# A change to a kernel

A Trainium2 kernel in Tile for eight cores. Each change is traced through the code before it is run; then its result is given, and at the end why.

## The inputs

From the reference program:

~~~python
D_MODEL = 2048
BATCH = 1
SEQ = 512
DEPTH = 1
D_MIX = D_MODEL
D_CONV = D_MIX // 2
CONV_WIDTH = 3
N_HEADS = 8
HEAD_DIM = 128
D_ATTN = N_HEADS * HEAD_DIM
N_KV_HEADS = 2
GQA_GROUP = N_HEADS // N_KV_HEADS
D_KV = N_KV_HEADS * HEAD_DIM
N_BRANCH = 3
CMP_LEN = 32
CMP_STRIDE = 16
CMP_HIDDEN = 256
SLC_LEN = 64
N_SLC = 16
WINDOW = 512
Q_BLOCK = 128
ROPE_THETA = 10000.0
D_FF = 4 * D_MODEL
EPS = 1e-6
FORCE_BONUS = 1e4
D_IN = 3 * D_CONV + D_ATTN + 2 * N_BRANCH * D_KV + N_BRANCH * N_HEADS
kernel_name = "hybrid_shortconv_nsa_adaln_block"
_drawn_inputs = setup_float32
def setup_float32(seed: int = 0) -> dict:
    key = jax.random.key(0)
    ks = jax.random.split(key, 24)
    f32 = jnp.float32
    def nrm(k, shape, s):
        return jax.random.normal(k, shape, f32) * s
    L = DEPTH
    return {
        "x": nrm(ks[0], (BATCH, SEQ, D_MODEL), 1.0),
        "c": nrm(ks[1], (BATCH, D_MODEL), 1.0),
        "w_ada": nrm(ks[2], (L, D_MODEL, 6 * D_MODEL), 0.5 * D_MODEL ** -0.5),
        "b_ada": nrm(ks[3], (L, 6 * D_MODEL), 0.02),
        "norm1_g": 1.0 + nrm(ks[4], (L, D_MODEL), 0.02),
        "w_in": nrm(ks[5], (L, D_MODEL, D_IN), D_MODEL ** -0.5),
        "conv_w": nrm(ks[6], (L, CONV_WIDTH, D_CONV), CONV_WIDTH ** -0.5),
        "conv_b": nrm(ks[7], (L, D_CONV), 0.02),
        "cmp_pe_k": nrm(ks[8], (L, CMP_LEN, HEAD_DIM), 0.1),
        "cmp_pe_v": nrm(ks[9], (L, CMP_LEN, HEAD_DIM), 0.1),
        "cmp_w1_k": nrm(ks[10], (L, CMP_LEN * HEAD_DIM, CMP_HIDDEN), (CMP_LEN * HEAD_DIM) ** -0.5),
        "cmp_w2_k": nrm(ks[11], (L, CMP_HIDDEN, HEAD_DIM), CMP_HIDDEN ** -0.5),
        "cmp_w1_v": nrm(ks[12], (L, CMP_LEN * HEAD_DIM, CMP_HIDDEN), (CMP_LEN * HEAD_DIM) ** -0.5),
        "cmp_w2_v": nrm(ks[13], (L, CMP_HIDDEN, HEAD_DIM), CMP_HIDDEN ** -0.5),
        "gnorm_conv_g": 1.0 + nrm(ks[14], (L, D_CONV), 0.02),
        "gnorm_attn_g": 1.0 + nrm(ks[15], (L, D_ATTN), 0.02),
        "w_out": nrm(ks[16], (L, D_MIX, D_MODEL), D_MIX ** -0.5),
        "norm2_g": 1.0 + nrm(ks[17], (L, D_MODEL), 0.02),
        "w_ff1": nrm(ks[18], (L, D_MODEL, D_FF), D_MODEL ** -0.5),
        "w_ff2": nrm(ks[19], (L, D_FF, D_MODEL), D_FF ** -0.5),
        "normf_g": 1.0 + nrm(ks[20], (D_MODEL,), 0.02),
    }
def setup_float32(seed=0):
    import zlib
    import numpy as np
    out = dict(_drawn_inputs(seed))
    spreads = {}
    factors = {'norm1_g': 7.133,
     'conv_b': 191.53,
     'cmp_pe_k': 8.0,
     'cmp_pe_v': 13.234,
     'gnorm_conv_g': 112.316,
     'gnorm_attn_g': 109.901,
     'norm2_g': 18.091,
     'normf_g': 24.011}
    for name, (base, spread) in spreads.items():
        noise = np.random.default_rng([zlib.crc32(name.encode()), seed]).standard_normal(out[name].shape)
        drawn = base * np.exp(spread * noise) if base else spread * noise
        out[name] = __import__('jax').numpy.asarray(drawn.astype(out[name].dtype))
    for name, factor in factors.items():
        out[name] = (out[name] * factor).astype(out[name].dtype)
    return out
def setup_inputs():
    return {k: jnp.asarray(v).astype(jnp.bfloat16) for k, v in setup_float32(0).items()}
~~~

## The kernel

This version passes the check below. Parts that the changes do not touch are left out, as marked.

~~~python
import numpy as np
import ml_dtypes
import concourse.bass as bass
from concourse import mybir
BF = mybir.dt.bfloat16
F32 = mybir.dt.float32
FP = mybir.dt.float16
ALU = mybir.AluOpType
ACT = mybir.ActivationFunctionType
AX = mybir.AxisListType
EPS = 1e-6
ALL = [list(range(8))]
EIGHT = ("core_a", "core_b", "hbm")
def input_shard_spec():
    return {
        "norm1_g": (None, EIGHT),
        "norm2_g": (None, EIGHT),
        "conv_w": (None, None, EIGHT),
        "conv_b": (None, EIGHT),
        "gnorm_conv_g": (None, EIGHT),
        "gnorm_attn_g": (None, EIGHT),
        "normf_g": (EIGHT,),
# ... lines 23 to 47 left out
def kernel(tc, ins, outs):
    nc = tc.nc
    V, S, G, P, SP = nc.vector, nc.scalar, nc.gpsimd, nc.tensor, nc.sync
    out = outs[0]
    ET = mybir.EngineType
# ... lines 53 to 62 left out
    pidV = V.partition_id()
    chain = []
    def wload(o, i, depth=3):
        ins_ = SP.dma_start(out=o, in_=i)
        if len(chain) >= depth:
            tc.add_manual_dep(
                ins_.ins,
                chain[-depth].ins.name,
                mybir.DependencyInfo(mybir.DependencyClass.Sync, mybir.DependencyReason.DATA),
                reason="dma depth",
            )
        chain.append(ins_)
        return ins_
    pending = []
    def fill(ns):
        t = 0
        while pending and t < ns:
            try:
                t += next(pending[0])
            except StopIteration:
                pending.pop(0)
    def drain(gen):
        if gen in pending:
            while pending[0] is not gen:
                fill(1)
            while pending and pending[0] is gen:
                fill(1)
# ... lines 90 to 93 left out
    ):
        def ps(tag, shape, dt=F32):
            n = {"mm": 2, "s": 3, "t": 2, "o": 1}[tag]
            return PS.tile(shape, dt, tag=tag, bufs=n, name="ps_" + tag)
        ident = K.tile([128, 128], BF, name="ident")
        idf = K.tile([128, 128], F32, name="idf")
        cc = K.tile([128, 2], F32, name="cc")
        mhalf = K.tile([128, 4], F32, name="mhalf")
        ones = K.tile([128, 1], BF, name="ones")
        wff1 = K.tile([128, 16, 1024], BF, name="wff1")
        vec = K.tile([128, 40], F32, name="vec")
        xo = K.tile([128, 4, 256], BF, name="xo")
        g12 = K.tile([128, 2, 256], BF, name="g12")
        nfB = K.tile([128, 256], F32, name="nfB")
        m2 = K.tile([128, 4], F32, name="m2")
        x1 = K.tile([128, 4, 256], F32, name="x1")
        e1 = K.tile([128, 8, 4], F32, name="e1")
        h2p = [K.tile([128, 259], BF, name=f"h2p{c}") for c in range(4)]
        x1b = [K.tile([128, 256], BF, name=f"x1b{c}") for c in range(4)]
        jk2 = K.tile([128, 256], BF, name="jk2")
        V.memset(mhalf[:], -0.5)
        V.memset(ones[:], 1.0)
        def rsq(o, ss, scale, tmp):
            V.tensor_scalar(out=tmp, in0=ss, scalar1=scale, scalar2=EPS, op0=ALU.mult, op1=ALU.add)
            G.tensor_tensor(out=o, in0=tmp, in1=mhalf[:, 0 : o.shape[-1]], op=ALU.pow)
        with tc.sbuf_pool(name="early", bufs=1) as E, tc.sbuf_pool(name="wk", bufs=2) as W:
            tab = E.tile([128, 1280], FP, name="tab")
            msk = E.tile([128, 640], BF, name="msk")
# ... lines 122 to 125 left out
            ycA = E.tile([128, 8, 516], BF, name="ycA")
            yaA = [E.tile([128, 8, 129], BF, name=f"yaA{c}") for c in range(4)]
            wgA = E.tile([128, 8, 48], BF, name="wgA")
            kvA = E.tile([128, 8, 512], FP, name="kvA")
            hidA = E.tile([128, 8, 62], F32, name="hidA")
# ... lines 131 to 138 left out
            def ag(o, i, pat="R p f -> S p R f", a2a=False):
                s = sem.pop(0)
                kw = dict(rearrange=pat) if a2a else dict(repeat=pat)
                inc = cc1.remote_dma_broadcast_einops(o, i, remote_sem=s, **kw)
                cc1.wait_inc(s, inc, acquire=[o])
            crow = E.tile([16, 128], BF, name="crow")
            rows1 = E.tile([14, 128], BF, name="rows1")
            rows2 = E.tile([26, 128], BF, name="rows2")
            ada1 = E.tile([128, 16, 2, 256], BF, tag="b16", bufs=2, name="ada")
            x = E.tile([128, 4, 2048], BF, tag="b16", bufs=2, name="x")
# ... lines 149 to 153 left out
            for h in range(2):
                S.dma_start(out=rows1[6 * h : 6 * h + 6, :], in_=bsrc[h, bass.ds(pidA, 1), :, :])
            def xload(c):
                wload(x[:, c, :], ins["x"][0, c * 128 : (c + 1) * 128, :])
            xload(0)
            pidS = SP.partition_id()
            def ada_load(t, js):
                for kh in range(2):
                    for n, j in enumerate(js):
                        wload(
                            t[:, 8 * kh : 8 * kh + 8, n, :],
                            asrc[:, 8 * kh : 8 * kh + 8, j, bass.ds(pidS * 256, 256)],
                        )
            ada_load(ada1, [0, 1])
            for c in (1, 2, 3):
                xload(c)
            wsrc = ins["w_in"][0, :, :].rearrange("(k p) n -> p k n", p=128)
            wkv = E.tile([128, 16, 256], BF, tag="w8", bufs=2, name="wkv")
# ... lines 172 to 176 left out
            wgp = E.tile([128, 2, 24], BF, name="wgp")
# ... lines 178 to 181 left out
            wqc = [E.tile([128, 16, 128], BF, tag="wqc", bufs=4, name=f"wqc{n}") for n in range(4)]
# ... lines 183 to 185 left out
            def either(out_, k_, v_):
                a_ = SP.dma_start(out=out_, in_=k_, cond=isk)
                b_ = SP.dma_start(out=out_, in_=v_, cond=isv)
                tc.declare_no_dep(b_.ins, a_.ins, reason="only one of the two runs")
            either(rows2[8:24, :], ins["cmp_pe_k"][0, :, :], ins["cmp_pe_v"][0, :, :])
            cw1 = E.tile([128, 16, 256], BF, tag="w8", bufs=2, name="cw1")
# ... lines 192 to 199 left out
            for n, off in ((1, 1024), (2, 2048)):
                for kh in range(2):
# ... lines 202 to 204 left out
                    )
            SP.dma_start(out=msk[:], in_=d_msk[:, 0:640])
            cw2 = E.tile([128, 2, 2, 128], BF, name="cw2")
            for n, nm in enumerate(("cmp_w2_k", "cmp_w2_v")):
                SP.dma_start(out=cw2[:, n, :, :], in_=ins[nm][0, :, :].rearrange("(t p) n -> p t n", p=128))
# ... lines 210 to 213 left out
            ada2 = E.tile([128, 16, 2, 256], BF, tag="b16", bufs=2, name="ada2")
            ada_load(ada2, [2, 5])
            wout = E.tile([128, 16, 256], BF, tag="w8", bufs=2, name="wout")
# ... lines 217 to 219 left out
            ada3 = E.tile([128, 16, 2, 256], BF, tag="b16", bufs=2, name="ada3")
# ... lines 221 to 231 left out
            cT = E.tile([128, 16], F32, name="cT")
            V.tensor_copy(cT[:], pc[:])
            th = E.tile([128, 16], F32, name="th")
            S.activation(th[:], cT[:], ACT.Tanh, scale=0.5)
            V.tensor_scalar(out=th[:], in0=th[:], scalar1=0.5, scalar2=0.5, op0=ALU.mult, op1=ALU.add)
            sc = E.tile([128, 16], FP, name="sc")
# ... lines 238 to 242 left out
            def b_of(j):
                return vec[:, j : j + 7 : 6]
            def gemv(t, pg):
                for kt in range(16):
                    for n in range(2):
                        for h in range(2):
                            P.matmul(
                                pg[:, 2 * n + h : 2 * n + h + 1],
                                lhsT=t[:, kt, n, h * 128 : (h + 1) * 128], rhs=sc[:, kt : kt + 1],
                                start=(kt == 0 and n == 0 and h == 0), stop=(kt == 15 and n == 1 and h == 1),
                            )
                            yield 33
            hT = K.tile([128, 16, 512], FP, tag="hT", name="hT")
            rr = [W.tile([128, 1], F32, bufs=4, name="r") for _ in range(4)]
            xs = {}
            def xsq(c):
                sa = W.tile([128, 1], F32, name="sa")
                sb = W.tile([128, 1], F32, name="sb")
                jk = E.tile([128, 2, 1024], BF, tag="jkz", name="jk")
                S.activation(jk[:, 0, :], x[:, c, 0:1024], ACT.Square, accum_out=sa[:])
                V.scalar_tensor_tensor(
                    out=jk[:, 1, :], in0=x[:, c, 1024:2048], scalar=1.0, in1=x[:, c, 1024:2048],
                    op0=ALU.mult, op1=ALU.mult, accum_out=sb[:],
                )
                tmp = W.tile([128, 1], F32, name="tmp")
                V.tensor_scalar(out=tmp[:], in0=sb[:], scalar1=sa[:], scalar2=None, op0=ALU.add)
                rsq(rr[c][:], tmp[:], 1.0 / 2048, tmp[:])
            def xdg(c):
                dg = W.tile([128, 128], FP, name="dg")
                V.tensor_scalar(out=dg[:], in0=ident[:], scalar1=rr[c][:], scalar2=None, op0=ALU.mult)
                return dg
            def xtrans(c, dg):
                for kq in range(4):
                    pt = ps("mm" if kq % 2 else "s", [128, 4, 128])
                    for k in range(4):
                        kt = 4 * kq + k
                        P.matmul(
                            pt[:, k, :], lhsT=x[:, c, kt * 128 : (kt + 1) * 128], rhs=dg[:],
                            start=True, stop=True,
                        )
                    dst = hT[:, 4 * kq : 4 * kq + 4, c * 128 : (c + 1) * 128]
                    if kq % 2 == 0:
                        S.copy(dst, pt[:])
                    else:
                        V.tensor_copy(dst, pt[:])
            xsq(0)
            xtrans(0, xdg(0))
            pg = ps("t", [128, 4])
            for _ in gemv(ada1, pg):
                pass
            e1p = E.tile([128, 4], F32, name="e1p")
            t1 = E.tile([128, 2], F32, name="t1")
            V.tensor_tensor(out=e1p[:, 2:4], in0=pg[:, 0:2], in1=b_of(0), op=ALU.add)
            V.tensor_tensor(out=t1[:], in0=pg[:, 2:4], in1=b_of(1), op=ALU.add)
            V.scalar_tensor_tensor(
                out=e1p[:, 0:2], in0=t1[:], scalar=1.0, in1=vec[:, 12:14], op0=ALU.add, op1=ALU.mult
            )
            ag(e1[:], e1p[:])
            S.dma_start(out=rows2[0:2, :], in_=ins["norm2_g"][0, :].rearrange("(k p) -> k p", p=128))
            S.dma_start(out=rows2[2:5, :], in_=ins["conv_w"][0, :, :])
            xsq(1)
            xsq(2)
            xtrans(1, xdg(1))
            xsq(3)
            xtrans(2, xdg(2))
            xtrans(3, xdg(3))
# ... lines 309 to 325 left out
            ckv = E.tile([128, 512], FP, tag="c1", name="ckv")
            skv = E.tile([128, 512], FP, tag="c2", name="skv")
# ... lines 328 to 330 left out
            def projg(w, pm):
                for kt in range(16):
                    P.matmul(pm[:], lhsT=w(kt), rhs=hT[:, kt, :], start=(kt == 0), stop=(kt == 15))
                    yield 263
            def steps(g, n=1000):
                for _ in range(n):
                    if next(g, None) is None:
                        return
            def rope1(pm, scale):
                u = W.tile([128, 512], FP, name="u")
                S.activation(u[:], pm[:], ACT.Copy, scale=scale)
                return u
            def rope2(u, co, si, dst):
                pr = ps("t", [128, 512])
                P.matmul(pr[:], lhsT=rotM, rhs=u[:], start=True, stop=True)
                a = W.tile([128, 512], FP, bufs=1, name="ra")
                b = W.tile([128, 512], FP, bufs=1, name="rb")
                V.tensor_tensor(out=a[:], in0=u[:], in1=co, op=ALU.mult)
                V.tensor_tensor(out=b[:], in0=pr[:], in1=si, op=ALU.mult)
                return V.tensor_tensor(out=dst, in0=a[:], in1=b[:], op=ALU.add)
            kvS = E.tile([128, 8, 512], FP, name="kvS")
# ... lines 352 to 362 left out
            pmq = ps("mm", [128, 512])
            gq = projg(lambda kt: wqc[0][:, kt, :], pmq)
            steps(gq, 5)
            kvdone = rope2(u1_, ckv[:], skv[:], kvS[:, 4, :])
            V.tensor_copy(kvS[:, 5:7, :], kvS[:, 4:5, :].to_broadcast([128, 2, 512]))
            S.copy(kvS[:, 7, :], kvS[:, 4, :])
            ag(kvA[:], kvS[:], "R p S f -> S p R f", a2a=True)
            tc.add_manual_dep(
                wb_[0].ins, kvdone.ins.name,
                mybir.DependencyInfo(mybir.DependencyClass.Sync, mybir.DependencyReason.DATA),
                reason="exchange first",
            )
            steps(gq)
            uq = rope1(pmq, 128.0 ** -0.5)
            pv2 = ps("t", [128, 26], BF)
            P.transpose(pv2[:], rows2[:], ident[0:26, 0:26])
            V.tensor_copy(vec[:, 14:40], pv2[:])
            kvc = E.tile([128, 3, 512], FP, name="kvc")
            V.memset(kvc[:, 2, :], 0.0)
            for g in range(2):
                V.tensor_copy(kvc[:, g, 0:496], kvS[:, 4 * g, bass.ds((pidV % 2) * 16, 496)])
            V.tensor_copy(kvc[:, 2, 0:16], vec[:, 22:38])
            wg = E.tile([128, 16, 3], BF, name="wg")
            V.tensor_copy(wg[:], wgA[:].rearrange("p r (h n) -> p (r h) n", h=2)[:, :, bass.ds(pidV * 3, 3)])
            hidS = E.tile([128, 8, 62], F32, name="hidS")
            qT = E.tile([128, 512], FP, name="qT")
            phs = []
            for t in range(2):
# ... lines 391 to 398 left out
                pec = E.tile([128, 1], F32, name=f"pec{t}")
# ... lines 400 to 415 left out
            gate = E.tile([128, 4, 3], F32, name="gate")
            S.activation(gate[:], pgt[:], ACT.Tanh, scale=0.5)
            V.tensor_scalar(out=gate[:], in0=gate[:], scalar1=0.5, scalar2=0.5, op0=ALU.mult, op1=ALU.add)
            vm = E.tile([128, 1], F32, name="vm")
            V.tensor_scalar(out=vm[:], in0=cmpb[:, 0, 0:1], scalar1=0.0, scalar2=None, op0=ALU.is_ge)
            V.tensor_tensor(out=gate[:, 0, 0:1], in0=gate[:, 0, 0:1], in1=vm[:], op=ALU.mult)
            ycp = E.tile([128, 516], BF, name="ycp")
            def conv():
                pm = ps("mm", [128, 512])
                yield from projg(lambda kt: wqc[1][:, kt, :], pm)
                ucs = E.tile([128, 512], BF, tag="c1", name="ucs")
# ... lines 427 to 429 left out
                vpad = E.tile([128, 514], BF, tag="c2", name="vpad")
                V.memset(vpad[:, 0:2], 0.0)
                V.tensor_tensor(out=vpad[:, 2:514], in0=pm[:], in1=ucs[:], op=ALU.mult)
                z = E.tile([128, 512], F32, tag="jkz", name="z")
                V.tensor_scalar(
                    out=z[:], in0=vpad[:, 2:514], scalar1=vec[:, 18:19], scalar2=vec[:, 19:20],
                    op0=ALU.mult, op1=ALU.add,
                )
# ... lines 438 to 447 left out
                ysq = E.tile([128, 512], BF, tag="c1", name="ysq")
# ... lines 449 to 451 left out
            def conv_end():
                yield from ()
                pq = ps("t", [128, 4])
                for c in range(4):
                    P.matmul(
                        pq[:, c : c + 1], lhsT=conv.ysq[:, c * 128 : (c + 1) * 128], rhs=ones[:],
                        start=True, stop=True,
                    )
                V.tensor_copy(ycp[:, 512:516], pq[:])
                ag(ycA[:], ycp[:])
            def mod_g():
                pg = ps("t", [128, 4])
                yield from gemv(ada2, pg)
                gcol = E.tile([128, 6], FP, name="gcol")
# ... lines 466 to 485 left out
            def mod_n2():
                pg = ps("t", [128, 4])
                yield from gemv(ada3, pg)
                V.tensor_tensor(out=m2[:, 2:4], in0=pg[:, 0:2], in1=b_of(3), op=ALU.add)
                t2 = E.tile([128, 2], F32, name="t2")
                V.tensor_tensor(out=t2[:], in0=pg[:, 2:4], in1=b_of(4), op=ALU.add)
                V.scalar_tensor_tensor(
                    out=m2[:, 0:2], in0=t2[:], scalar=1.0, in1=vec[:, 14:16], op0=ALU.add, op1=ALU.mult
                )
            g_conv, g_cend, g_mg, g_n2 = conv(), conv_end(), mod_g(), mod_n2()
            pending += [g_conv]
            kcT = E.tile([128, 128], FP, name="kcT")
            vcm = E.tile([128, 128], FP, name="vcm")
            Gt = E.tile([128, 2, 2, 128], FP, name="Gt")
            def gelu():
                hx = E.tile([128, 2, 62], F32, name="hx")
                ha = E.tile([128, 2, 62], F32, name="ha")
                hb = E.tile([128, 2, 62], F32, name="hb")
                V.tensor_tensor(out=hx[:], in0=hidA[:, 0:4:2, :], in1=hidA[:, 1:4:2, :], op=ALU.add)
                V.tensor_tensor(out=ha[:], in0=hx[:], in1=hx[:], op=ALU.mult)
                V.tensor_scalar(out=ha[:], in0=ha[:], scalar1=0.044715, scalar2=1.0, op0=ALU.mult, op1=ALU.add)
                V.tensor_tensor(out=ha[:], in0=ha[:], in1=hx[:], op=ALU.mult)
                S.activation(hb[:], ha[:], ACT.Tanh, scale=0.7978845608028654)
                V.tensor_scalar(out=hb[:], in0=hb[:], scalar1=0.5, scalar2=0.5, op0=ALU.mult, op1=ALU.add)
                V.memset(Gt[:], 0.0)
                V.tensor_tensor(
                    out=Gt[:, :, :, 0:31], in0=hb[:].rearrange("p k (t j) -> p k t j", t=2),
                    in1=hx[:].rearrange("p k (t j) -> p k t j", t=2), op=ALU.mult,
                )
            def cmp2():
                pk = ps("t", [128, 2, 128])
                for t in range(2):
                    P.matmul(pk[:, 0, :], lhsT=cw2[:, 0, t, :], rhs=Gt[:, 0, t, :], start=(t == 0), stop=(t == 1))
                for t in range(2):
                    P.matmul(pk[:, 1, :], lhsT=Gt[:, 1, t, :], rhs=cw2[:, 1, t, :], start=(t == 0), stop=(t == 1))
                V.tensor_copy(kcT[:], pk[:, 0, :])
                S.copy(vcm[:], pk[:, 1, :])
            kT = {1: kvA[:, 4, :], 2: kvA[:, 6, :]}
            vN = {}
            for b, sl in ((1, 5), (2, 7)):
                vN[b] = E.tile([128, 4, 128], FP, name=f"vN{b}")
            def vtrans():
                for b, sl in ((1, 5), (2, 7)):
                    pt = ps("t", [128, 4, 128], FP)
                    for kb in range(4):
                        P.transpose(pt[:, kb, :], kvA[:, sl, kb * 128 : (kb + 1) * 128], identF)
                    S.copy(vN[b][:], pt[:])
            st = [dict() for _ in range(4)]
            ptc = E.tile([128, 4, 128], BF, name="ptc")
            def a_s(c):
                n = (c + 1) * 128
                d = st[c]
                qc = qT[:, c * 128 : (c + 1) * 128]
                d["nm"] = W.tile([128, 2], F32, name="nm")
                d["rs"] = W.tile([128, 2], F32, name="rs")
                d["p"] = {}
                for b in (1, 2):
                    sp = ps("s", [128, n])
                    if n > 128:
                        P.matmul(sp[:, 0 : n - 128], lhsT=qc, rhs=kT[b][:, 0 : n - 128], start=True, stop=True)
                    P.matmul(sp[:, n - 128 : n], lhsT=qc, rhs=kT[b][:, n - 128 : n], start=True, stop=False)
                    P.matmul(sp[:, n - 128 : n], lhsT=ident[:], rhs=causal, start=False, stop=True)
                    V.tensor_reduce(out=d["nm"][:, b - 1 : b], in_=sp[:], axis=AX.X, op=ALU.max, negate=True)
                    pb = W.tile([128, n], BF, tag=f"pb{b}", name=f"pb{b}")
                    S.activation(
                        pb[:], sp[:], ACT.Exp, bias=d["nm"][:, b - 1 : b], accum_out=d["rs"][:, b - 1 : b]
                    )
                    d["p"][b] = pb
            def a_d(c):
                d = st[c]
                V.reciprocal(d["rs"][:], d["rs"][:])
                V.tensor_tensor(out=d["rs"][:], in0=d["rs"][:], in1=gate[:, c, 1:3], op=ALU.mult)
                d["dg"] = {}
                for b in (1, 2):
                    dg = W.tile([128, 128], BF, tag="dgw", bufs=4, name="dgw")
                    G.tensor_scalar(
                        out=dg[:], in0=ident[:], scalar1=d["rs"][:, b - 1 : b], scalar2=None, op0=ALU.mult
                    )
                    d["dg"][b] = dg
            def a_t(c):
                d = st[c]
                d["pt"] = {}
                for b in (1, 2):
                    pt = ps("t", [128, (c + 1) * 128])
                    for kb in range(c + 1):
                        P.matmul(
                            pt[:, kb * 128 : (kb + 1) * 128], lhsT=d["p"][b][:, kb * 128 : (kb + 1) * 128],
                            rhs=d["dg"][b][:], start=True, stop=True,
                        )
                    pts = E.tile([128, (c + 1) * 128], BF, name=f"pts{c}{b}")
                    if b == 1:
                        V.tensor_copy(pts[:], pt[:])
                    else:
                        S.copy(pts[:], pt[:])
                    d["pt"][b] = pts
            cm = {}
            def x_s():
                sp = ps("s", [128, 4, 128])
                for c in range(4):
                    P.matmul(
                        sp[:, c, :], lhsT=qT[:, c * 128 : (c + 1) * 128], rhs=kcT[:], start=True, stop=False
                    )
                    P.matmul(sp[:, c, :], lhsT=ident[:], rhs=cmpb[:, c, :], start=False, stop=True)
                nm = E.tile([128, 4], F32, name="nmc")
                rs = E.tile([128, 4], F32, name="rsc")
                V.tensor_reduce(out=nm[:], in_=sp[:], axis=AX.X, op=ALU.max, negate=True)
                pc_ = E.tile([128, 4, 128], BF, name="pcmp")
                for c in range(4):
                    S.activation(
                        pc_[:, c, :], sp[:, c, :], ACT.Exp, bias=nm[:, c : c + 1], accum_out=rs[:, c : c + 1]
                    )
                cm["p"], cm["rs"] = pc_, rs
            def x_d():
                rs = cm["rs"]
                V.reciprocal(rs[:], rs[:])
                V.tensor_tensor(out=rs[:], in0=rs[:], in1=gate[:, :, 0], op=ALU.mult)
                cm["dg"] = []
                for c in range(4):
                    dg = W.tile([128, 128], BF, tag="dgc", bufs=4, name="dgc")
                    G.tensor_scalar(out=dg[:], in0=ident[:], scalar1=rs[:, c : c + 1], scalar2=None, op0=ALU.mult)
                    cm["dg"].append(dg)
            def x_t():
                pt = ps("t", [128, 4, 128])
                for c in range(4):
                    P.matmul(pt[:, c, :], lhsT=cm["p"][:, c, :], rhs=cm["dg"][c][:], start=True, stop=True)
                S.copy(ptc[:], pt[:])
            def a_o(c):
                d = st[c]
                po = ps("o", [128, 128])
                P.matmul(po[:], lhsT=vcm[:], rhs=ptc[:, c, :], start=True, stop=False)
                for b in (1, 2):
                    for kb in range(c + 1):
                        P.matmul(
                            po[:], lhsT=vN[b][:, kb, :], rhs=d["pt"][b][:, kb * 128 : (kb + 1) * 128],
                            start=False, stop=(b == 2 and kb == c),
                        )
                d["yap"] = W.tile([128, 129], BF, name="yap")
                d["sq"] = W.tile([128, 128], BF, name="sq")
                S.activation(d["sq"][:], po[:], ACT.Square)
                V.tensor_scalar(
                    out=d["yap"][:, 0:128], in0=po[:], scalar1=vec[:, 21:22], scalar2=None, op0=ALU.mult
                )
            def a_q(c):
                d = st[c]
                pq = ps("o", [128, 1])
                P.matmul(pq[:], lhsT=d["sq"][:], rhs=ones[:], start=True, stop=True)
                V.tensor_copy(d["yap"][:, 128:129], pq[:])
                ag(yaA[c][:], d["yap"][:])
            fill(1500)
            vtrans()
            a_s(0)
            fill(1000)
            a_s(1)
            gelu()
            a_d(0)
            fill(1000)
            cmp2()
            a_t(0)
            fill(700)
            a_s(2)
            a_d(1)
            x_s()
            fill(1200)
            a_t(1)
            fill(800)
            a_d(2)
            a_s(3)
            x_d()
            fill(800)
            a_t(2)
            fill(800)
            x_t()
            a_d(3)
            fill(700)
            a_o(0)
            a_t(3)
            a_q(0)
            a_o(1)
            fill(500)
            a_q(1)
            a_o(2)
            drain(g_conv)
            pending += [g_mg]
            a_q(2)
            a_o(3)
            fill(900)
            steps(g_cend)
            a_q(3)
            drain(g_mg)
            ctx1.__exit__(None, None, None)
            h2T = K.tile([128, 4, 8, 259], BF, tag="hT", name="h2T")
# ... lines 677 to 679 left out
            rc = E.tile([128, 4], F32, name="rc")
            sc4 = E.tile([128, 4], F32, name="sc4")
            tc4 = E.tile([128, 4], F32, name="tc4")
            def o_c(c):
                pw = ps("mm" if c < 2 else "s", [128, 2, 256])
                for R in range(8):
                    P.matmul(
                        pw[:, 0, :], lhsT=ycA[:, R, c * 128 : (c + 1) * 128], rhs=wout[:, R, :],
                        start=(R == 0), stop=(R == 7),
                    )
                u1 = W.tile([128, 256], F32, name="u1")
                st[c]["u1"] = u1
                st[c]["pw"] = pw
            def o_a(c):
                d = st[c]
                pw, u1 = d["pw"], d["u1"]
                for R in range(8):
                    P.matmul(
                        pw[:, 1, :], lhsT=yaA[c][:, R, 0:128], rhs=wout[:, 8 + R, :],
                        start=(R == 0), stop=(R == 7),
                    )
                V.scalar_tensor_tensor(
                    out=u1[:], in0=pw[:, 0, :], scalar=rc[:, c : c + 1], in1=xo[:, c, :], op0=ALU.mult, op1=ALU.add
                )
                V.scalar_tensor_tensor(
                    out=x1b[c][:], in0=pw[:, 1, :], scalar=ra[:, c : c + 1], in1=u1[:], op0=ALU.mult, op1=ALU.add
                )
                with nc.allow_low_precision(reason="partial sum of squares travels as bf16"):
                    S.activation(jk2[:], x1b[c][:], ACT.Square, accum_out=h2p[c][:, 258:259])
                S.copy(h2p[c][:, 128:258:129], m2[:, 2:4])
            def o_x(c):
                d = st[c]
                V.scalar_tensor_tensor(
                    out=x1[:, c, :], in0=d["pw"][:, 1, :], scalar=ra[:, c : c + 1], in1=d["u1"][:],
                    op0=ALU.mult, op1=ALU.add,
                )
            def o_t(c):
                px = ps("t", [128, 2, 128], BF)
                for h in range(2):
                    P.transpose(px[:, h, :], x1b[c][:, h * 128 : (h + 1) * 128], ident[:])
                V.tensor_scalar(
                    out=h2p[c][:, 0:128], in0=px[:, 0, :], scalar1=m2[:, 0:1], scalar2=None, op0=ALU.mult,
                )
                S.activation(h2p[c][:, 129:257], px[:, 1, :], ACT.Copy, scale=m2[:, 1:2])
                ag(h2T[:, c, :, :], h2p[c][:])
            ra = E.tile([128, 4], F32, name="ra1")
            sa4 = E.tile([128, 4], F32, name="sa4")
            ta4 = E.tile([128, 4], F32, name="ta4")
# ... lines 728 to 731 left out
            def ra_of(c):
                V.tensor_reduce(
                    out=sa4[:, c : c + 1], in_=yaA[c][:, :, 128:129].rearrange("p r c -> p c r"),
                    axis=AX.X, op=ALU.add,
                )
                rsq(ra[:, c : c + 1], sa4[:, c : c + 1], 1.0 / 1024, ta4[:, c : c + 1])
# ... lines 738 to 740 left out
            steps(g_n2)
            o_a(0)
            o_c(1)
            o_t(0)
            o_x(0)
            o_a(1)
            o_c(2)
            o_t(1)
            o_x(1)
# ... lines 750 to 752 left out
            o_x(2)
            o_a(3)
# ... lines 755 to 757 left out
        with tc.sbuf_pool(name="late", bufs=1) as L, tc.sbuf_pool(name="wk2", bufs=2) as W:
            wff2 = L.tile([128, 64, 256], BF, name="wff2")
# ... lines 760 to 762 left out
            aT = [L.tile([128, 8, 8, 256], BF, name=f"aT{h}") for h in range(2)]
            fA = [L.tile([128, 8, 257], BF, name=f"fA{c}") for c in range(4)]
            r2B = L.tile([128, 4, 128], F32, name="r2B")
            shw = L.tile([128, 8], F32, name="shw")
            with tc.collective(
                replica_groups=ALL, shared_outs=[t[:] for t in aT] + [t[:] for t in fA], sems=12
            ) as cc1:
                sem = list(cc1.sems)
                def ag2(o, i, pat):
                    s = sem.pop(0)
                    inc = cc1.remote_dma_broadcast_einops(o, i, remote_sem=s, repeat=pat)
                    cc1.wait_inc(s, inc, acquire=[o])
                def r2_of(hf):
                    s2 = W.tile([128, 2], F32, name="s2")
                    r2 = W.tile([128, 2], F32, name="r2")
                    V.tensor_reduce(
                        out=s2[:], in_=h2T[:, 2 * hf : 2 * hf + 2, :, 258], axis=AX.X, op=ALU.add
                    )
                    rsq(r2[:], s2[:], 1.0 / 2048, s2[:])
                    return r2
                def r2_bc(hf, r2):
                    pr = ps("t", [128, 2, 128])
                    for c in range(2):
                        P.matmul(
                            pr[:, c, :], lhsT=r2[:, c : c + 1].to_broadcast([128, 128]), rhs=idf[:],
                            start=True, stop=True,
                        )
                    S.copy(r2B[:, 2 * hf : 2 * hf + 2, :], pr[:])
                def f1(hf, m):
                    w = 129 if hf == 0 else 128
                    pf = ps("mm", [128, 2, w])
                    for kt in range(16):
                        R, h = kt // 2, kt % 2
                        P.matmul(
                            pf[:], lhsT=wff1[:, kt, m * 128 : (m + 1) * 128],
                            rhs=h2T[:, 2 * hf : 2 * hf + 2, R, 129 * h : 129 * h + w],
                            start=(kt == 0), stop=(kt == 15),
                        )
                    return pf
                def f1e(hf, m, pf, dst):
                    if hf == 0:
                        V.tensor_copy(shw[:, m : m + 1], pf[:, 0, 128:129])
                    t = W.tile([128, 2, 128], F32, name="t")
                    V.tensor_tensor(
                        out=t[:], in0=pf[:, :, 0:128], in1=r2B[:, 2 * hf : 2 * hf + 2, :], op=ALU.mult
                    )
                    rl = W.tile([128, 256], F32, name="rl")
                    S.activation(rl[:], t[:].rearrange("p a b -> p (a b)"), ACT.Relu, bias=shw[:, m : m + 1])
                    V.tensor_tensor(out=dst, in0=rl[:], in1=rl[:], op=ALU.mult)
                fold = iter(range(16))
                def fold2():
                    q = next(fold, None)
                    if q is not None:
                        V.tensor_tensor(
                            out=wff2[:, 4 * q : 4 * q + 4, :], in0=wff2[:, 4 * q : 4 * q + 4, :],
                            in1=g12[:, 1:2, :].to_broadcast([128, 4, 256]), op=ALU.mult,
                        )
                for hf in range(2):
                    r2 = r2_of(hf)
                    for mp in range(4):
                        ap_ = W.tile([128, 2, 256], BF, tag="ap", bufs=3, name="ap")
                        for m in range(2):
                            pf = f1(hf, 2 * mp + m)
                            if mp == 0 and m == 0:
                                r2_bc(hf, r2)
# ... lines 828 to 835 left out
                for c in range(4):
# ... lines 837 to 844 left out
                    tt = W.tile([128, 256], F32, name="tt")
                    V.tensor_tensor(out=tt[:], in0=pf[:], in1=x1[:, c, :], op=ALU.add)
                    fp = W.tile([128, 257], BF, name="fp")
                    jk3 = W.tile([128, 256], BF, name="jk3")
# ... lines 849 to 852 left out
                    sf = W.tile([128, 1], F32, name="sf")
                    rf = W.tile([128, 1], F32, name="rf")
# ... lines 855 to 859 left out
                    for q in range(2):
                        fo = W.tile([128, 4, 256], BF, bufs=4, name="fo")
# ... lines 862 to 870 left out
~~~

## The check

Each version is built for the chip and then run in the instruction-level simulator with its race detector on. The run must end, and the outputs must be finite and agree with the reference within bounds. A version can fail by a data race, a semaphore race, a deadlock, NaN or inf, wrong values, a read of memory that it has not written, or a refusal by the build. The simulator fills memory that was never written with NaN and refuses most reads of bytes that still belong to an earlier tile. Tile gives a tile its slot at its first write; tiles of one tag take their slots in the order in which the code first writes them, while other ready work may be reordered; a deadlock over slots is found when the kernel is built.

## Change 1, to the kernel above

~~~diff
--- before.py
+++ after.py
@@ -156,6 +156,7 @@
             def xload(c):
                 wload(x[:, c, :], ins["x"][0, c * 128 : (c + 1) * 128, :])
             xload(0)
+            xload(1)
             pidS = SP.partition_id()
             def ada_load(t, js):
                 for kh in range(2):
@@ -165,7 +166,7 @@
                             asrc[:, 8 * kh : 8 * kh + 8, j, bass.ds(pidS * 256, 256)],
                         )
             ada_load(ada1, [0, 1])
-            for c in (1, 2, 3):
+            for c in (2, 3):
                 xload(c)
             wsrc = ins["w_in"][0, :, :].rearrange("(k p) n -> p k n", p=128)
             wkv = E.tile([128, 16, 256], BF, tag="w8", bufs=2, name="wkv")
@@ -204,13 +205,13 @@
                         wsrc[:, 8 * kh : 8 * kh + 8, bass.ds(off + pidS * 128, 128)],
                     )
             SP.dma_start(out=msk[:], in_=d_msk[:, 0:640])
-            cw2 = E.tile([128, 2, 2, 128], BF, name="cw2")
-            for n, nm in enumerate(("cmp_w2_k", "cmp_w2_v")):
-                SP.dma_start(out=cw2[:, n, :, :], in_=ins[nm][0, :, :].rearrange("(t p) n -> p t n", p=128))
             wb_ = [
                 wload(wqc[3][:, 8 * kh : 8 * kh + 8, :], wsrc[:, 8 * kh : 8 * kh + 8, bass.ds(pidS * 128, 128)])
                 for kh in range(2)
             ]
+            cw2 = E.tile([128, 2, 2, 128], BF, name="cw2")
+            for n, nm in enumerate(("cmp_w2_k", "cmp_w2_v")):
+                SP.dma_start(out=cw2[:, n, :, :], in_=ins[nm][0, :, :].rearrange("(t p) n -> p t n", p=128))
             ada2 = E.tile([128, 16, 2, 256], BF, tag="b16", bufs=2, name="ada2")
             ada_load(ada2, [2, 5])
             wout = E.tile([128, 16, 256], BF, tag="w8", bufs=2, name="wout")
@@ -254,14 +255,13 @@
                             yield 33
             hT = K.tile([128, 16, 512], FP, tag="hT", name="hT")
             rr = [W.tile([128, 1], F32, bufs=4, name="r") for _ in range(4)]
-            xs = {}
-            def xsq(c):
+            jk = E.tile([128, 2048], BF, tag="jkz", name="jk")
+            def xsq(c, na=1088):
                 sa = W.tile([128, 1], F32, name="sa")
                 sb = W.tile([128, 1], F32, name="sb")
-                jk = E.tile([128, 2, 1024], BF, tag="jkz", name="jk")
-                S.activation(jk[:, 0, :], x[:, c, 0:1024], ACT.Square, accum_out=sa[:])
+                S.activation(jk[:, 0:na], x[:, c, 0:na], ACT.Square, accum_out=sa[:])
                 V.scalar_tensor_tensor(
-                    out=jk[:, 1, :], in0=x[:, c, 1024:2048], scalar=1.0, in1=x[:, c, 1024:2048],
+                    out=jk[:, na:2048], in0=x[:, c, na:2048], scalar=1.0, in1=x[:, c, na:2048],
                     op0=ALU.mult, op1=ALU.mult, accum_out=sb[:],
                 )
                 tmp = W.tile([128, 1], F32, name="tmp")
@@ -286,23 +286,23 @@
                     else:
                         V.tensor_copy(dst, pt[:])
             xsq(0)
+            pg = ps("t", [128, 4])
+            e1p = E.tile([128, 4], F32, name="e1p")
+            t1 = E.tile([128, 2], F32, name="t1")
             xtrans(0, xdg(0))
-            pg = ps("t", [128, 4])
+            xsq(1)
+            S.dma_start(out=rows2[0:2, :], in_=ins["norm2_g"][0, :].rearrange("(k p) -> k p", p=128))
+            S.dma_start(out=rows2[2:5, :], in_=ins["conv_w"][0, :, :])
+            xtrans(1, xdg(1))
             for _ in gemv(ada1, pg):
                 pass
-            e1p = E.tile([128, 4], F32, name="e1p")
-            t1 = E.tile([128, 2], F32, name="t1")
             V.tensor_tensor(out=e1p[:, 2:4], in0=pg[:, 0:2], in1=b_of(0), op=ALU.add)
             V.tensor_tensor(out=t1[:], in0=pg[:, 2:4], in1=b_of(1), op=ALU.add)
             V.scalar_tensor_tensor(
                 out=e1p[:, 0:2], in0=t1[:], scalar=1.0, in1=vec[:, 12:14], op0=ALU.add, op1=ALU.mult
             )
             ag(e1[:], e1p[:])
-            S.dma_start(out=rows2[0:2, :], in_=ins["norm2_g"][0, :].rearrange("(k p) -> k p", p=128))
-            S.dma_start(out=rows2[2:5, :], in_=ins["conv_w"][0, :, :])
-            xsq(1)
             xsq(2)
-            xtrans(1, xdg(1))
             xsq(3)
             xtrans(2, xdg(2))
             xtrans(3, xdg(3))
@@ -362,25 +362,27 @@
             u1_ = rope1(pm1, 1.0)
             pmq = ps("mm", [128, 512])
             gq = projg(lambda kt: wqc[0][:, kt, :], pmq)
-            steps(gq, 5)
-            kvdone = rope2(u1_, ckv[:], skv[:], kvS[:, 4, :])
+            steps(gq, 2)
+            rope2(u1_, ckv[:], skv[:], kvS[:, 4, :])
             V.tensor_copy(kvS[:, 5:7, :], kvS[:, 4:5, :].to_broadcast([128, 2, 512]))
             S.copy(kvS[:, 7, :], kvS[:, 4, :])
             ag(kvA[:], kvS[:], "R p S f -> S p R f", a2a=True)
+            steps(gq)
+            uq = rope1(pmq, 128.0 ** -0.5)
+            Gt = E.tile([128, 2, 2, 128], FP, name="Gt")
+            G.memset(Gt[:], 0.0)
+            kvc = E.tile([128, 3, 512], FP, name="kvc")
+            V.memset(kvc[:, 2, :], 0.0)
+            for g in range(2):
+                kvdone = V.tensor_copy(kvc[:, g, 0:496], kvS[:, 4 * g, bass.ds((pidV % 2) * 16, 496)])
             tc.add_manual_dep(
                 wb_[0].ins, kvdone.ins.name,
                 mybir.DependencyInfo(mybir.DependencyClass.Sync, mybir.DependencyReason.DATA),
                 reason="exchange first",
             )
-            steps(gq)
-            uq = rope1(pmq, 128.0 ** -0.5)
             pv2 = ps("t", [128, 26], BF)
             P.transpose(pv2[:], rows2[:], ident[0:26, 0:26])
             V.tensor_copy(vec[:, 14:40], pv2[:])
-            kvc = E.tile([128, 3, 512], FP, name="kvc")
-            V.memset(kvc[:, 2, :], 0.0)
-            for g in range(2):
-                V.tensor_copy(kvc[:, g, 0:496], kvS[:, 4 * g, bass.ds((pidV % 2) * 16, 496)])
             V.tensor_copy(kvc[:, 2, 0:16], vec[:, 22:38])
             wg = E.tile([128, 16, 3], BF, name="wg")
             V.tensor_copy(wg[:], wgA[:].rearrange("p r (h n) -> p (r h) n", h=2)[:, :, bass.ds(pidV * 3, 3)])
@@ -431,10 +433,7 @@
                 V.memset(vpad[:, 0:2], 0.0)
                 V.tensor_tensor(out=vpad[:, 2:514], in0=pm[:], in1=ucs[:], op=ALU.mult)
                 z = E.tile([128, 512], F32, tag="jkz", name="z")
-                V.tensor_scalar(
-                    out=z[:], in0=vpad[:, 2:514], scalar1=vec[:, 18:19], scalar2=vec[:, 19:20],
-                    op0=ALU.mult, op1=ALU.add,
-                )
+                S.activation(z[:], vpad[:, 2:514], ACT.Identity, bias=vec[:, 19:20], scale=vec[:, 18:19])
                 yield 0
                 for k in (1, 0):
                     V.scalar_tensor_tensor(
@@ -496,21 +495,20 @@
             pending += [g_conv]
             kcT = E.tile([128, 128], FP, name="kcT")
             vcm = E.tile([128, 128], FP, name="vcm")
-            Gt = E.tile([128, 2, 2, 128], FP, name="Gt")
             def gelu():
                 hx = E.tile([128, 2, 62], F32, name="hx")
                 ha = E.tile([128, 2, 62], F32, name="ha")
-                hb = E.tile([128, 2, 62], F32, name="hb")
                 V.tensor_tensor(out=hx[:], in0=hidA[:, 0:4:2, :], in1=hidA[:, 1:4:2, :], op=ALU.add)
                 V.tensor_tensor(out=ha[:], in0=hx[:], in1=hx[:], op=ALU.mult)
-                V.tensor_scalar(out=ha[:], in0=ha[:], scalar1=0.044715, scalar2=1.0, op0=ALU.mult, op1=ALU.add)
-                V.tensor_tensor(out=ha[:], in0=ha[:], in1=hx[:], op=ALU.mult)
-                S.activation(hb[:], ha[:], ACT.Tanh, scale=0.7978845608028654)
-                V.tensor_scalar(out=hb[:], in0=hb[:], scalar1=0.5, scalar2=0.5, op0=ALU.mult, op1=ALU.add)
-                V.memset(Gt[:], 0.0)
-                V.tensor_tensor(
-                    out=Gt[:, :, :, 0:31], in0=hb[:].rearrange("p k (t j) -> p k t j", t=2),
-                    in1=hx[:].rearrange("p k (t j) -> p k t j", t=2), op=ALU.mult,
+                V.scalar_tensor_tensor(
+                    out=ha[:], in0=ha[:], scalar=1.0 / 0.044715, in1=hx[:], op0=ALU.add, op1=ALU.mult
+                )
+                S.activation(ha[:], ha[:], ACT.Tanh, scale=0.7978845608028654 * 0.044715)
+                return hx, ha
+            def gelu2(hx, ha):
+                V.scalar_tensor_tensor(
+                    out=Gt[:, :, :, 0:31], in0=ha[:].rearrange("p k (t j) -> p k t j", t=2), scalar=1.0,
+                    in1=hx[:].rearrange("p k (t j) -> p k t j", t=2), op0=ALU.add, op1=ALU.mult,
                 )
             def cmp2():
                 pk = ps("t", [128, 2, 128])
@@ -518,8 +516,8 @@
                     P.matmul(pk[:, 0, :], lhsT=cw2[:, 0, t, :], rhs=Gt[:, 0, t, :], start=(t == 0), stop=(t == 1))
                 for t in range(2):
                     P.matmul(pk[:, 1, :], lhsT=Gt[:, 1, t, :], rhs=cw2[:, 1, t, :], start=(t == 0), stop=(t == 1))
-                V.tensor_copy(kcT[:], pk[:, 0, :])
-                S.copy(vcm[:], pk[:, 1, :])
+                S.activation(kcT[:], pk[:, 0, :], ACT.Copy, scale=0.5)
+                S.activation(vcm[:], pk[:, 1, :], ACT.Copy, scale=0.5)
             kT = {1: kvA[:, 4, :], 2: kvA[:, 6, :]}
             vN = {}
             for b, sl in ((1, 5), (2, 7)):
@@ -558,7 +556,7 @@
                 d["dg"] = {}
                 for b in (1, 2):
                     dg = W.tile([128, 128], BF, tag="dgw", bufs=4, name="dgw")
-                    G.tensor_scalar(
+                    V.tensor_scalar(
                         out=dg[:], in0=ident[:], scalar1=d["rs"][:, b - 1 : b], scalar2=None, op0=ALU.mult
                     )
                     d["dg"][b] = dg
@@ -602,7 +600,7 @@
                 cm["dg"] = []
                 for c in range(4):
                     dg = W.tile([128, 128], BF, tag="dgc", bufs=4, name="dgc")
-                    G.tensor_scalar(out=dg[:], in0=ident[:], scalar1=rs[:, c : c + 1], scalar2=None, op0=ALU.mult)
+                    V.tensor_scalar(out=dg[:], in0=ident[:], scalar1=rs[:, c : c + 1], scalar2=None, op0=ALU.mult)
                     cm["dg"].append(dg)
             def x_t():
                 pt = ps("t", [128, 4, 128])
@@ -622,54 +620,53 @@
                 d["yap"] = W.tile([128, 129], BF, name="yap")
                 d["sq"] = W.tile([128, 128], BF, name="sq")
                 S.activation(d["sq"][:], po[:], ACT.Square)
-                V.tensor_scalar(
-                    out=d["yap"][:, 0:128], in0=po[:], scalar1=vec[:, 21:22], scalar2=None, op0=ALU.mult
-                )
+                S.activation(d["yap"][:, 0:128], po[:], ACT.Copy, scale=vec[:, 21:22])
             def a_q(c):
                 d = st[c]
                 pq = ps("o", [128, 1])
                 P.matmul(pq[:], lhsT=d["sq"][:], rhs=ones[:], start=True, stop=True)
                 V.tensor_copy(d["yap"][:, 128:129], pq[:])
                 ag(yaA[c][:], d["yap"][:])
-            fill(1500)
+            pending += [g_cend, g_mg]
+            fill(500)
             vtrans()
             a_s(0)
-            fill(1000)
+            fill(900)
             a_s(1)
-            gelu()
             a_d(0)
-            fill(1000)
+            fill(600)
+            a_t(0)
+            ge = gelu()
+            fill(900)
+            a_d(1)
+            gelu2(*ge)
+            a_s(2)
+            fill(500)
             cmp2()
-            a_t(0)
-            fill(700)
-            a_s(2)
-            a_d(1)
+            a_t(1)
+            fill(900)
             x_s()
-            fill(1200)
-            a_t(1)
-            fill(800)
             a_d(2)
             a_s(3)
+            fill(900)
+            a_t(2)
             x_d()
-            fill(800)
-            a_t(2)
-            fill(800)
+            fill(900)
+            a_d(3)
             x_t()
-            a_d(3)
+            fill(500)
+            a_t(3)
+            a_o(0)
+            fill(500)
+            a_o(1)
+            a_q(0)
+            fill(500)
+            a_o(2)
+            a_q(1)
+            fill(500)
+            a_o(3)
+            a_q(2)
             fill(700)
-            a_o(0)
-            a_t(3)
-            a_q(0)
-            a_o(1)
-            fill(500)
-            a_q(1)
-            a_o(2)
-            drain(g_conv)
-            pending += [g_mg]
-            a_q(2)
-            a_o(3)
-            fill(900)
-            steps(g_cend)
             a_q(3)
             drain(g_mg)
             ctx1.__exit__(None, None, None)
@@ -680,6 +677,14 @@
             rc = E.tile([128, 4], F32, name="rc")
             sc4 = E.tile([128, 4], F32, name="sc4")
             tc4 = E.tile([128, 4], F32, name="tc4")
+            def r2_of(hf):
+                s2 = K.tile([128, 2], F32, name=f"s2{hf}")
+                r2 = K.tile([128, 2], F32, name=f"r2{hf}")
+                V.tensor_reduce(
+                    out=s2[:], in_=h2T[:, 2 * hf : 2 * hf + 2, :, 258], axis=AX.X, op=ALU.add
+                )
+                rsq(r2[:], s2[:], 1.0 / 2048, s2[:])
+                return r2
             def o_c(c):
                 pw = ps("mm" if c < 2 else "s", [128, 2, 256])
                 for R in range(8):
@@ -688,6 +693,9 @@
                         start=(R == 0), stop=(R == 7),
                     )
                 u1 = W.tile([128, 256], F32, name="u1")
+                V.scalar_tensor_tensor(
+                    out=u1[:], in0=pw[:, 0, :], scalar=rc[:, c : c + 1], in1=xo[:, c, :], op0=ALU.mult, op1=ALU.add
+                )
                 st[c]["u1"] = u1
                 st[c]["pw"] = pw
             def o_a(c):
@@ -698,9 +706,6 @@
                         pw[:, 1, :], lhsT=yaA[c][:, R, 0:128], rhs=wout[:, 8 + R, :],
                         start=(R == 0), stop=(R == 7),
                     )
-                V.scalar_tensor_tensor(
-                    out=u1[:], in0=pw[:, 0, :], scalar=rc[:, c : c + 1], in1=xo[:, c, :], op0=ALU.mult, op1=ALU.add
-                )
                 V.scalar_tensor_tensor(
                     out=x1b[c][:], in0=pw[:, 1, :], scalar=ra[:, c : c + 1], in1=u1[:], op0=ALU.mult, op1=ALU.add
                 )
@@ -738,20 +743,21 @@
             for c in range(4):
                 ra_of(c)
             o_c(0)
+            o_c(1)
             steps(g_n2)
             o_a(0)
-            o_c(1)
+            o_a(1)
             o_t(0)
-            o_x(0)
-            o_a(1)
             o_c(2)
             o_t(1)
+            o_x(0)
             o_x(1)
             o_a(2)
             o_c(3)
             o_t(2)
+            o_a(3)
             o_x(2)
-            o_a(3)
+            r2a = r2_of(0)
             o_t(3)
             o_x(3)
             ctx2.__exit__(None, None, None)
@@ -772,14 +778,6 @@
                     s = sem.pop(0)
                     inc = cc1.remote_dma_broadcast_einops(o, i, remote_sem=s, repeat=pat)
                     cc1.wait_inc(s, inc, acquire=[o])
-                def r2_of(hf):
-                    s2 = W.tile([128, 2], F32, name="s2")
-                    r2 = W.tile([128, 2], F32, name="r2")
-                    V.tensor_reduce(
-                        out=s2[:], in_=h2T[:, 2 * hf : 2 * hf + 2, :, 258], axis=AX.X, op=ALU.add
-                    )
-                    rsq(r2[:], s2[:], 1.0 / 2048, s2[:])
-                    return r2
                 def r2_bc(hf, r2):
                     pr = ps("t", [128, 2, 128])
                     for c in range(2):
@@ -818,13 +816,16 @@
                             in1=g12[:, 1:2, :].to_broadcast([128, 4, 256]), op=ALU.mult,
                         )
                 for hf in range(2):
-                    r2 = r2_of(hf)
                     for mp in range(4):
                         ap_ = W.tile([128, 2, 256], BF, tag="ap", bufs=3, name="ap")
+                        if hf == 0 and mp == 1:
+                            r2b = r2_of(1)
                         for m in range(2):
                             pf = f1(hf, 2 * mp + m)
-                            if mp == 0 and m == 0:
-                                r2_bc(hf, r2)
+                            if hf == 0 and mp == 0 and m == 0:
+                                r2_bc(0, r2a)
+                            if hf == 0 and mp == 3 and m == 0:
+                                r2_bc(1, r2b)
                             f1e(hf, 2 * mp + m, pf, ap_[:, m, :])
                             if hf == 1:
                                 fold2()
~~~

### Trace

1. Hunks, in order.
   - `xload(1)` moves ahead of `ada_load(ada1, ...)`: tile `x`, the `chain` list.
   - The `cw2` loads move behind `wb_` on the SP queue.
   - `jk` becomes one [128, 2048] tile of tag `jkz`, split at 1088; `xs` is dropped.
   - `pg`, `e1p`, `t1` are named earlier; `xsq(1)`, two `rows2` DMAs and `xtrans(1)` move before the first gemv.
   - `steps(gq, 5)` becomes 2. `kvdone` becomes a `kvc` copy. `Gt` is cleared on GpSimd, earlier.
   - `z` moves to ScalarE. The GELU is rewritten as `gelu` and `gelu2`; `cmp2` scales by 0.5.
   - `dgw` and `dgc` move to VectorE; the `yap` scaling moves to ScalarE.
   - `g_cend` and `g_mg` join `pending`, and the attention calls are reordered (tags `t`, `s`, `o`, `yap`, `sq`, `pb`, `dgw`).
   - `r2_of` moves with `K` tiles. `u1` is written in `o_c`, and the output calls are reordered (tags `u1`, `mm`, `s`). `r2_bc(1, r2b)` moves into the hf=0 pass.

2. Loads. `chain` holds each `wload` with the default depth to the one three before it, so one extra load before `ada1` only shifts the window. Every edge from `wload` still points backwards. Tag `b16` has two slots: `ada1` and `x`, then `ada2` and `ada3`. The first two remain the first written. No slot moves.

3. Can `wb_[0]` wait on something that needs `wb_[0]`? The edge now runs from `kvdone = V.tensor_copy(kvc[:, g, 0:496], ...)`, kept from the last trip, g=1. That copy needs `kvS[:, 4, :]`, so it needs `rope2`, `u1_` and the tables. The printed code between needs `wqc[0]` through `gq`, while `wb_` fills `wqc[3]`; with `bufs=4` for n=0..3 no slot passes between them. `cw2`, `ada2` and `wout` stand behind `wb_`, yet their readers are `cmp2`, `mod_g`, `o_c` and `o_a`, all later than `kvdone`. There is no cycle.

4. `jk`. Four calls write columns 0:1088 on ScalarE and 1088:2048 on VectorE; nothing printed reads it. The size is 4096 bytes in both versions (2·1024·2 and 2048·2). `z`, the next printed tile of `jkz`, takes the slot once all eight writes are over. The two accumulators cover 1088 + 960 = 2048 columns, so `tmp` is still the full sum of squares.

5. `pg` takes a `t` bank only at its first matmul, and `xtrans(1)` uses `mm` and `s`. `x[:, 1, :]` is loaded by then. `rows2[0:2]` and `rows2[2:5]` are still written before `P.transpose(pv2[:], rows2[:], ...)`, on every row they had. The early DMAs name no operand that is produced late.

6. `z` on ScalarE: `scale=vec[:, 18:19]`, `bias=vec[:, 19:20]`. The Trainium skill's page "ScalarE: Activation LUTs" gives func(scale·in + bias), with both allowed as per-partition pointers, and lists identity as a function. Columns 14:40 of `vec` are copied from `pv2` before conv runs. Row 4 of `rows2` is the last conv tap, which lands at 18. The values match the old multiply-add. The same form covers `ACT.Copy` with `scale=vec[:, 21:22]` from PSUM into `yap`.

7. GELU arithmetic. `ha` = (x² + 1/0.044715)·x, and tanh takes 0.79788·0.044715 times that, which is 0.79788(x + 0.044715x³). `gelu2` writes (tanh + 1)·x, twice the GELU, and `cmp2` multiplies both halves by 0.5. Doubling in fp16 costs no precision. Who writes `Gt` columns 31:128? `G.memset(Gt[:], 0.0)` clears all of it; Tile orders that before the overlapping VectorE write. GpSimd only touches SBUF here.

8. Generators. `pending` is [`g_conv`, `g_cend`, `g_mg`]. `conv_end` yields nothing, so `fill` runs its whole body at one `next` and pops it. It follows `g_conv`, which leaves `conv.ysq` as the old order did. With three 16-step projections at 263, conv has 48 such steps; the fills up to `a_q(3)` take about 38 (500→2, 600→3, 700→3, 900→4). So conv's tail, `conv_end` and `mod_g` run inside `drain(g_mg)`, before `ctx1.__exit__`. `mod_g` then holds a `t` bank against no `a_t`. Even if it started sooner, two `t` banks leave one for short-lived tiles. `ag` pops semaphores in trace order, alike on every core, and the number of printed calls is unchanged.

9. Attention slots.
   - `pb` (2): `a_s(2)` needs `a_t(0)`, already traced; `a_s(3)` needs `a_t(1)`, traced.
   - `dgw` (4): `a_d(2)` needs `a_t(0)`, and `a_d(3)` needs `a_t(1)`.
   - `nm`, `rs` (2): `a_s(2)` follows `a_d(0)`, and `a_s(3)` follows `a_d(1)`.
   - `yap`, `sq` (2): 0 and 1, then `a_q(0)` before `a_o(2)`, and `a_q(1)` before `a_o(3)`.
   - `o` (1): po0, po1, pq0, po2, pq1, po3, pq2, pq3; each is read out by instructions traced before the next first write.
   
   Data: `cmp2` precedes `x_s`, `x_t` precedes `a_o(0)`, and `a_t(3)` precedes `a_o(3)`.

10. `u1`, two slots, first written in `o_c` now. Calls: `o_c(0)`, `o_c(1)`, `o_a(0)`, `o_a(1)`, `o_t(0)`, `o_c(2)`, `o_t(1)`, `o_x(0)`. The third `u1` needs the first one's slot, and the last reader of that, `o_x(0)`, is traced after `o_c(2)`. Does this lock? `o_x(0)` reads `pw` 0, `ra` and `u1` 0, and writes `x1[:, 0, :]`; it needs nothing from the third `u1`. The only held order is within tag `u1`, and `o_x` first-writes no `u1`. It is ready work, so it can be placed ahead of the blocked write. `pw` 2 is in tag `s`, so its matmuls do not wait on `mm`. The fourth `u1` needs `o_x(1)`, traced before `o_c(3)`. The wait resolves; it costs order, not progress.

11. `rc` is now read in `o_c(0)`. Its writer lies in left-out code. The diff's context shows lines 738–740 to be the `ra_of` loop and `o_c(0)`. Since the old `o_a(0)` already read `rc` and `steps(g_n2)` does not write it, the writer must be in 728–731, before `o_c(0)`.

12. `r2_of(0)` reads `h2T[:, 0:2, :, 258]` after `o_t(0)` and `o_t(1)`, whose `ag` acquires those chunks. Each core sends chunks 0 and 1 without needing `r2a`, so no cross-core cycle forms. `r2_of(1)` follows all four exchanges. `r2_bc(0, r2a)` precedes `f1e(0, 0)`. `r2_bc(1, r2b)` at mp=3 follows `r2b` at mp=1 and precedes every hf=1 use. It writes `r2B[:, 2:4]` while hf=0 reads `r2B[:, 0:2]`. The `K` additions are four 8-byte tiles, offset by the removed `hb` and late tiles.

13. Weighing: no data, semaphore, numeric or operand fault stands. The riskiest new access is the third `u1` write, whose slot is freed by a later-traced instruction. It is closed by `in1=d["u1"][:]` in `o_x(0)`, which depends on nothing blocked. Should a fault show after all, a slot deadlock there is the likeliest. The forecast is a pass.

Verdict before the run: it passes the check (chance of passing: 85 in 100).

### Result

The version deadlocked.

~~~text
concourse.bass_interp.DeadlockException: Deadlock detected!
Tile u1_1258 (needed by I-1259, InstTensorScalarPtr from kernel.py::696) is waiting for a slot of tag 'u1' (without tag= or offset=, a tile's tag is its name) of pool 'wk' (bufs=2); all of that tag's slots are held by u1_1138, u1_1149.
If the tiles on a line above must be live at the same time, raise bufs= for their tag or give some of them another tag.
Core 0, ins I-1263, InstTensorScalarPtr from kernel.py::725 deadlocked waiting for instruction I-1259, InstTensorScalarPtr from kernel.py::696 to start in instruction I-1263
Core 0, ins I-1264, InstActivation from kernel.py::728 deadlocked waiting for instruction I-1263, InstTensorScalarPtr from kernel.py::725 to complete in instruction I-1264
Core 0, ins I-1265, InstRemoteDMABroadcastHostgenTriggerAnt from kernel.py::142 deadlocked waiting for instruction I-1264, InstActivation from kernel.py::728 to complete in instruction I-1265
Core 0, ins I-1265, InstRemoteDMABroadcastHostgenTriggerAnt from kernel.py::142 deadlocked waiting for instruction I-1263, InstTensorScalarPtr from kernel.py::725 to complete in instruction I-1265
Core 0, ins I-1266, InstRemoteWaitInc from kernel.py::143 deadlocked waiting for instruction I-1265, InstRemoteDMABroadcastHostgenTriggerAnt from kernel.py::142 to complete in instruction I-1266
Core 0, ins I-1267, InstTensorScalarPtr from kernel.py::717 deadlocked waiting for instruction I-1263, InstTensorScalarPtr from kernel.py::725 to start in instruction I-1267
Core 0, ins I-1268, InstTensorScalarPtr from kernel.py::717 deadlocked waiting for instruction I-1267, InstTensorScalarPtr from kernel.py::717 to start in instruction I-1268
Core 0, ins I-1269, InstMatmult from kernel.py::705 deadlocked waiting for instruction I-1259, InstTensorScalarPtr from kernel.py::696 to complete in instruction I-1269
[cut]
~~~

## Trying a fix

The message names `u1_1258`, the tile of `o_c(2)`. Its first write, I-1259 on VectorE, needs a slot of tag `u1`, and both (bufs=2) are held by `u1_1138` and `u1_1149`, the tiles of `o_c(0)` and `o_c(1)`. Their last readers are `o_x(0)` and `o_x(1)`, I-1267 and I-1268. Those stand behind I-1263, the `h2p` write of `o_t(1)`, which must start after I-1259 on the same engine, so the held write blocks its own release. The change set this off by moving the `u1` write from `o_a` into `o_c` with `o_x(0)` traced after `o_c(2)`. The list is cut after I-1269. A repair must trace `o_x(0)` before `o_c(2)`; a third slot would need space that is not printed. `o_c(3)` already follows `o_x(1)`.

~~~diff
--- before.py
+++ after.py
@@ -749,7 +749,7 @@
             o_a(1)
             o_t(0)
+            o_x(0)
             o_c(2)
             o_t(1)
-            o_x(0)
             o_x(1)
             o_a(2)
~~~

`o_x(0)` reads `pw`, `ra` and `u1` of chunk 0, all ready after `o_a(0)`, so the slot is free before `o_c(2)` writes the third `u1`. `o_x(1)` frees the other before `o_c(3)`. At most two `u1` tiles are live, and no space or PSUM bank is added. The remaining risk is a second fault hidden behind the build's deadlock, in the moved exchanges or left-out lines; the printed orders give no sign of one. Chance of passing: 88 in 100.

The patched version passed the check.

The run confirms that the slot wait is gone and that no second fault was hidden behind it in the simulator; the patched version was not run on a chip. The patch cures the fault. It gives up only the place of `o_x(0)` behind `o_c(2)` and `o_t(1)`. "A repair must trace `o_x(0)` before `o_c(2)`" is too strong: `bufs=3` for `u1`, space permitting, or the write back in `o_a` would also do by the count of slots; neither was run.

## Why change 1 failed

Tile gives a tile its slot at its first write. Other ready work may be reordered, but here the messages show the reader queued later on the writer's engine held behind the blocked first write.

In the earlier kernel `u1` was first written in `o_a`, and both `o_x(0)` and `o_x(1)` stood before `o_a(2)`, and `o_x(2)` before `o_a(3)`, so a slot was free for the third and the fourth write.

On a chip. The build stops while the instructions are being ordered, so no program exists and nothing reaches a chip.

The trace in hindsight. Step 10 went wrong. It found the right place, traced the calls correctly and noted that `o_x(0)` is "traced after `o_c(2)`". It then concluded: "It is ready work, so it can be placed ahead of the blocked write." That took a permission as a guarantee. Its sentence "The only held order is within tag `u1`" was false too: the messages show `o_x(0)` held behind the `h2p` write of `o_t(1)`, and that behind the blocked write.

Counting first writes against last readers would have shown the fault: three first writes of `u1` come before the first `o_x`, with two slots. Step 9 made this count for `pb`, `dgw` and `yap`, and accepted them because the freeing reader was traced earlier; step 10 dropped that test. The patched version meets it.

Step 13 repeated the error by calling the wait closed because `o_x(0)` "depends on nothing blocked". It did rank a slot deadlock as the likeliest fault.

To carry over. When a change moves a tile's first write earlier or its last reader later, count the first writes of that tag traced before the oldest tile's last reader. If they exceed `bufs` and that reader is queued behind the blocked write on its engine, or behind anything that waits for that write, do not count on reordering to free the slot.
